# A change to a kernel

A Trainium2 kernel in raw Bass. Each change is traced through the code before it is run; then its result is given, and at the end why.

## The inputs

From the reference program:

~~~python
D_MODEL = 1024
BATCH = 1
SEQ = 256
DEPTH = 1
CONV_A_WIDTH = 512
CONV_A_K = 3
DN_HEADS = 8
DN_DK = 128
DN_DV = 128
DN_CONV_K = 5
CHUNK = 64
DN_QK = DN_HEADS * DN_DK
DN_VW = DN_HEADS * DN_DV
N_BRANCH = 2
D_FF = 2816
N_MOD = 9
EPS = 1e-6
SPLIT_SIZES = (
    CONV_A_WIDTH,
    CONV_A_WIDTH,
    CONV_A_WIDTH,
    2 * DN_QK + DN_VW,
    DN_VW,
    4 * DN_HEADS,
    N_BRANCH * D_MODEL,
)
IN_COLS = sum(SPLIT_SIZES)
SPLIT_OFFSETS = tuple(int(v) for v in np.cumsum(SPLIT_SIZES)[:-1])
DEPTH_2 = 2
N_MIXERS = 2
N_ATTN_LAYERS = (DEPTH_2 + 1) // 2
N_MLSTM_LAYERS = DEPTH_2 // 2
DA_HEADS = 8
DA_HEAD_DIM = 64
DA_V_DIM = 2 * DA_HEAD_DIM
DA_PROJ = 3 * DA_HEADS * 2 * DA_HEAD_DIM
Q_BLOCK = 128
REL_BUCKETS = 32
REL_MAX_DIST = 128
ML_HEADS = 4
ML_V_DIM = D_MODEL // ML_HEADS
ML_QK_DIM = ML_V_DIM // 2
ML_CHUNK = 64
CONV_WIDTH = 4
ML_QK_WIDTH = 2 * ML_HEADS * ML_QK_DIM
ML_V_WIDTH = ML_HEADS * ML_V_DIM
D_FF_2 = 4 * D_MODEL
_drawn_inputs = setup_inputs
def setup_inputs(seed=0):
    out = dict(first_inputs(seed))
    for name, value in second_inputs(seed + 1).items():
        if name != "x":
            out[name + "_2"] = value
    return out
def setup_inputs(seed=0):
    import zlib
    import numpy as np
    out = dict(_drawn_inputs(seed))
    spreads = {}
    factors = {'norm_ffn1': 4.169,
     'dn_norm': 8.0,
     'norm_ffn2': 7.014,
     'attn_lambda_q1_2': 8.0,
     'mlstm_norm_2': 2.844,
     'mlstm_b_i_2': 64.0,
     'mlstm_conv_b_2': 33.446,
     'mlstm_head_norm_2': 3.848}
    for name, (base, spread) in spreads.items():
        noise = np.random.default_rng([zlib.crc32(name.encode()), seed]).standard_normal(out[name].shape)
        drawn = base * np.exp(spread * noise) if base else spread * noise
        out[name] = __import__('jax').numpy.asarray(drawn.astype(out[name].dtype))
    for name, factor in factors.items():
        out[name] = (out[name] * factor).astype(out[name].dtype)
    return out
~~~

## The kernel

This version passes the check below. Parts that the changes do not touch are left out, as marked.

~~~python
from contextlib import ExitStack
import concourse.bass as bass
import numpy as np
from concourse import mybir
F32 = mybir.dt.float32
F32R = mybir.dt.float32r
ALU = mybir.AluOpType
ACT = mybir.ActivationFunctionType
AX = mybir.AxisListType
P = 128
S = 256
D = 1024
# ... lines 13 to 19 left out
CH = 64
# ... lines 21 to 29 left out
HALVES = 4
NRM = dict(ffn1=0, mix=8, ffn2=16, final=24, attn=32, mlstm=40, mlp=48, final2=64)
# ... lines 32 to 37 left out
def constants():
    r = np.arange(P)
    half, loc = r // CH, r % CH
    same = (half[:, None] == half[None, :])
    fwd = same & (loc[:, None] <= loc[None, :])
    bwd = same & (loc[:, None] >= loc[None, :])
    low = (half == 0)
# ... lines 45 to 47 left out
    def compact(m):
        return np.stack([m[t, half[t] * CH + i] for t in range(P)])
# ... lines 50 to 78 left out
    after = np.where(k[None, :] >= q[:, None], 0.0, NEG)
# ... lines 80 to 101 left out
class Plan:
    def __init__(self):
        self.slab, self.slabs, self.loads, self.sums, self.key = {}, [], [], {}, []
        self.uses, self.due = [0, 0, 0, 0], []
        self.shared, self.seen = {}, {0: 0, 1: 0, 10: 0}
    def weight(self, key, w, k0, nk, col, wide=False):
        self.slab[key] = len(self.slabs)
# ... lines 109 to 111 left out
        self.loads += self.due
        self.due = []
    def group(self, *key):
        if key[0] in ("ada", "mod") and key[1] in APART:
            b = 5 if key[0] == "ada" else 6
            at = b - 4
        elif key[0] in PAIRED:
            b, at = (10, 13)[self.uses[3] % 2], 0
            if b == 10:
                self.share(key, {0: (self.uses[0] + 1) // 2, 1: self.uses[0] // 2})
            self.sums[key] = (b, self.uses[3] // 2)
            self.uses[3] += 1
            return
        else:
            b, at = self.uses[0] % 2, 0
            self.share(key, {10: (self.uses[3] + 1) // 2})
        self.sums[key] = (b, self.uses[at] if at else self.uses[0] // 2)
        self.uses[at] += 1
# ... lines 130 to 132 left out
    def ada(self, p, late=True, halves=(0, 1)):
        parts = [("ada", 2 * p + a) for a in halves]
        if late:
            self.due += parts
        else:
            self.loads += parts
        if p not in BY_VECTOR:
            self.group("ada", p)
    def bank(self, *key):
        return self.sums[key]
def make_plan(A):
    plan = Plan()
    w_in = A["w_in"][0]
    for p in (2, 3):
# ... lines 147 to 155 stand in the diff
            plan.group(name, j)
    def ffn(name, up, down):
        ups, downs, mods = ADA[name]
        for i in range(11):
            for t in range(2):
                plan.weight((name, i, t), up, 0, 8, i * SLAB + t * FF)
                plan.group(name, i, t)
            if i in ups:
                plan.ada(ups[i], halves=(0,))
            if i - 1 in ups:
                plan.ada(ups[i - 1], halves=(1,))
            if i - 2 in ups:
                plan.group("mod", ups[i - 2])
            if name == "f2" and i == 0:
                plan.group("mod", 16)
        for g in range(4):
            for q in range(3):
                plan.weight((name + "d", g, q), down, 8 * q, min(8, KF - 8 * q), g * SLAB)
            plan.group(name + "d", g)
            if g in downs:
                plan.ada(downs[g])
            if g in mods:
                plan.group("mod", mods[g])
        if 4 in mods:
            plan.group("mod", mods[4])
    def mlp(name, w1, w2):
        columns(name, w1, 16)
        for g in range(4):
            for q in range(4):
# ... lines 185 to 193 stand in the diff
            plan.group(kind, key)
        elif kind == "ada":
            plan.ada(key)
        elif kind == "mod":
            plan.group("mod", key)
        elif kind == "row":
            pass
        elif kind == "ya":
            plan.weight((kind, key), A["w_a_out"][0], 0, 4, key * 2 * SLAB, True)
            plan.group("ya", key, 0)
            plan.group("ya", key, 1)
        else:
            first = {"b": 0, "c": 512, "v": 1024, "z": 4608, "ga": 5664, "gb": 6688}[kind]
            plan.weight((kind, key), w_in, 0, 8, first + key * SLAB)
            plan.group(kind, key)
    columns("wb", A["w_b_out"][0], 4)
    columns("wo", A["w_out"][0], 4)
    plan.ada(16)
    ffn("f2", A["w_ffn2_up"][0], A["w_ffn2_down"][0])
    for j in AQKV:
        plan.weight(("aqkv", j), A["attn_w_in_2"][0], 0, 8, j * SLAB)
        plan.group("aqkv", j)
    for part in range(2):
        for j in range(2):
            plan.weight(("ao", part, j), A["attn_w_out_2"][0], 4 * part, 4, 2 * j * SLAB, True)
            plan.group("ao", part, j, 0)
            plan.group("ao", part, j, 1)
    mlp("m0", A["mlp_w1_2"][0], A["mlp_w2_2"][0])
    for kind, j in MSLABS:
        plan.weight((kind, j), A["mlstm_w_in_2"][0], 0, 8, (j if kind == "mqk" else 4 + j) * SLAB)
        plan.group(kind, j)
    columns("mo", A["mlstm_w_out_2"][0], 4)
    mlp("m1", A["mlp_w1_2"][1], A["mlp_w2_2"][1])
    return plan
ADA = {"f1": ({0: 4, 2: 5, 4: 6, 6: 7, 8: 8}, {0: 9, 1: 10, 2: 11, 3: 12}, {1: 9, 2: 10, 3: 11, 4: 12}),
       "f2": ({1: 17}, {}, {})}
BY_VECTOR = (4, 5, 6, 7, 8, 17)
BY_TENSOR = (2, 3, 0, 1, 9, 10, 11, 12, 13, 14, 15, 16)
MSLABS = ([("mqk", 0), ("mqk", 2), ("mvo", 0), ("mqk", 1), ("mvo", 1), ("mqk", 3)]
          + [("mvo", j) for j in range(2, 8)])
MSILU = (0, 2, 1, 3)
# ... lines 235 to 241 stand in the diff
    out = []
    for i, item in enumerate(items):
        out += [("mod", p) for j, p in pairs.items() if i == j + 3]
        out.append(item)
        out += [("row", p) for j, p in pairs.items() if i == j + 1]
        out += [("ada", p) for j, p in pairs.items() if i == j]
    return out
FIRST = [("qkv", (0, 0)), ("z", 0), ("qkv", (0, 1)), ("z", 1)] + [("qkv", (0, j)) for j in range(2, 6)]
FILL = with_ada([("c", 0), ("c", 1)] + [("qkv", (1, j)) for j in range(6)]
# ... lines 251 to 259 left out
def build(nc, A, out):
# ... lines 261 to 264 left out
    plan = make_plan(A)
# ... lines 266 to 269 left out
    with ctx:
# ... lines 271 to 460 left out
        NORMS = ["ffn1", "mix", "ffn2", "attn", "mlp0", "mlstm", "mlp1", "final2"]
        SPLIT = NORMS[:-1]
        LATE = NORMS[3:]
        MID = {"f1": 0, "f2": 11, "m0": 22, "m1": 38}
        @block.sync
        def _(sp):
            def load(i):
                kind, n = plan.loads[i]
                r = i % SLOTS
                if i >= SLOTS:
                    before, m = plan.loads[i - SLOTS]
                    if before == "ada":
# ... lines 473 to 475 left out
                        else:
                            sp.wait_ge(s("ada_sums"), 2 * BY_TENSOR.index(p) + a + 1)
# ... lines 478 to 481 left out
                if kind == "ada":
# ... lines 483 to 524 left out
        def _(pool):
            pool.memset(cpad, 0.0).then_inc(s("cpad_zero"), 1)
            for n in range(LAST + 1):
                for h in ((0, 1) if by_pool(n) else (1,)):
                    src, k = raw_half(n, h)
                    half = (2 * n + h) % HALVES
                    pool.wait_ge(hi_ready, 2 * n + h + 1)
                    for kt in range(k):
                        pool.tensor_tensor(w_lo[half][:, kt, :], src[:, kt, :], w_hi[half][:, kt, :].bitcast(F32),
# ... lines 534 to 545 left out
        def _(pe):
            def open_bank(*key):
                b, before = plan.bank(*key)
                if before:
                    pe.wait_ge(bank_free[b], before)
                for other, n in plan.shared.get(key, ()):
                    pe.wait_ge(bank_free[other], n)
                return b
            def ada_sums(p, halves=(0, 1)):
                b = open_bank("ada", p) if 0 in halves else plan.bank("ada", p)[0]
                for a in halves:
                    r = arrived(pe, ("ada", 2 * p + a))
                    for k in range(4):
                        mm = pe.matmul(bank(b)[32 * k:32 * k + 32, :], cpad[:, 4 * a + k, :], raw4[r][:, k, :],
                                       start=(a == 0), stop=(a == 1), skip_group_check=True)
                    mm.then_inc(s("ada_sums"), 1)
            def mod_sums(p):
                if p in BY_VECTOR:
                    pe.wait_ge(s("row_sums"), 2 * BY_VECTOR.index(p) + 2)
                else:
                    b, before = plan.bank("ada", p)
                    pe.wait_ge(bank_free[b], before + 1)
                b = open_bank("mod", p)
                for q in range(4):
# ... lines 570 to 576 stand in the diff
                ks = range(0, 4) if wide else kparts(nk)[h]
                if h == 0:
# ... lines 579 to 584 stand in the diff
                        pe.wait_ge(ready[0], ready[1] + (k0 + kt) // ready[2] + 1)
                    x, y = (w[i][:, kt - ks.start, m * P:(m + 1) * P] for w in (w_hi, w_lo))
                    z = hl(k0 + kt)
                    if b >= 10:
                        o = bank(b - 10 + m)
                        pe.matmul(two(b - 10 + m), x, z, start=(first and kt == ks.start), stop=False,
                                  skip_group_check=True)
                        mm = pe.matmul(o[:, 0:S], y, z[:, 0, :], start=False, stop=(last and kt == ks.stop - 1),
                                       skip_group_check=True)
                        continue
                    for q, (a, c) in enumerate(((x, 0), (x, 1), (y, 0))):
                        mm = pe.matmul(bank(b)[:, m * S:(m + 1) * S], a, z[c] if type(z) is tuple else z[:, c, :],
                                       start=(first and m == 0 and kt == ks.start and q == 0),
                                       stop=(last and kt == ks.stop - 1 and q == 2), skip_group_check=True)
                mm.then_inc(halves_done, 1)
            U, MIDS = (lambda k: u_hl[:, k]), (lambda k: mid_hl[:, :, k])
            MH = lambda k: (m_hl[0][:, k, :], m_hl[1][:, k, :])
            def slab(key, group, hl, q=0, nq=1, ready=None):
                n = plan.slab[key]
                b = open_bank(*group) if q == 0 else plan.bank(*group)[0]
                half(n, 0, b, hl, q == 0, False, ready)
# ... lines 606 to 611 stand in the diff
            def squares(norm, tiles=(0, 1, 6, 7)):
                v = NORMS.index(norm)
                if 0 in tiles:
                    pe.wait_ge(s("sum_ready"), v + 1)
                for k in (0, 1) if norm in LATE[:-1] else tiles:
                    if k == 6:
                        pe.wait_ge(s("sq_ready"), 4 * v + 4)
                    last = k == (1 if norm in LATE[:-1] else 7)
                    if norm == "final2":
                        for t in range(2):
                            mm = pe.matmul(bank(2)[:, t:t + 1], uf[:, k, t * P:(t + 1) * P], cs("ones")[:, 0:1],
                                           start=(k == 0 and t == 0), stop=last, skip_group_check=True)
                        continue
                    mm = pe.matmul(bank(2)[:, 0:S], cs("ones"), uf[:, k, :], start=(k == 0), stop=last,
                                   skip_group_check=True)
                    if norm == "attn":
                        mm = pe.matmul(bank(2)[:, S:2 * S], cs("ones"), sq2[0][:, k, :], start=False, stop=last,
                                       skip_group_check=True)
                if 6 in tiles:
                    mm.then_inc(s("ss_ready"), 1)
            def ffn(name, norm, then):
                ups, downs, mods = ADA[name]
# ... lines 634 to 640 stand in the diff
                        mod_sums(16)
                for g in range(4):
                    for q in range(3):
                        slab((name + "d", g, q), (name + "d", g), MIDS, q, 3, (s("mid_ready"), MID[name], 2))
                    if g in mods:
# ... lines 646 to 655 stand in the diff
                for j in range(n):
                    slab((name, j), (name, j), hl, ready=ready if j == 0 else None)
                    if due and j == 0:
                        squares(due)
                if pair:
                    squares(then, (0, 1))
                    ada_sums(pair, (0,))
                    squares(then, (6, 7))
                    ada_sums(pair, (1,))
            def turned_out(c):
# ... lines 666 to 672 left out
            def mlp(name, norm, then):
                columns(name, 16, U, u_ready(norm), due=norm)
                for g in range(4):
                    for q in range(4):
                        slab((name + "d", g, q), (name + "d", g), MIDS, q, 4, (s("mid_ready"), MID[name], 2))
                    if g and then == "final2":
                        turned_out(g - 1)
            pe.wait_ge(s("c_ready"), 1)
            ada_sums(2)
            pe.wait_ge(s("consts_in"), 16)
            pe.wait_ge(s("x_in"), 16)
            for k in range(KD):
                for t in range(2):
                    mm = pe.transpose(bank(3 + k // 2)[:, (k % 2) * S + t * P:(k % 2) * S + (t + 1) * P],
# ... lines 687 to 707 stand in the diff
                    if kind == "ada":
                        ada_sums(key)
                    elif kind == "mod":
                        mod_sums(key)
                    elif kind == "row":
                        pass
                    elif kind == "ya":
                        for h in range(2):
                            b = open_bank("ya", key, h)
                            pe.wait_ge(s("ya_ready"), 2)
                            half(plan.slab[(kind, key)], h, b, lambda k: ya_hl[:, k], True, True)
                            yield
                    else:
                        b = open_bank(kind, key)
                        first = u_ready("mix") if (kind, key) == FIRST[0] else None
                        for h in range(2):
                            half(plan.slab[(kind, key)], h, b, U, h == 0, h == 1, first)
                            yield
            def mixer():
                pieces = fill_pieces(FIRST + FILL)
# ... lines 728 to 736 stand in the diff
                    if i == 9:
                        mod_sums(13)
                for b, key in ((5, ("ada", 13)), (6, ("mod", 13))):
                    pe.wait_ge(bank_free[b], plan.bank(*key)[1] + 1)
                for hh in range(2):
                    def fill(place):
                        for _ in range(FILLS[hh].get(place, 0)):
                            next(pieces)
                    delta(hh, fill)
                for _ in pieces:
                    pass
                follow.next("d_dp")
                columns("wb", 4, U, (s("yb_ready"), 0, 4))
                columns("wo", 4, (lambda k: mg_hl[:, k]), (s("mg_ready"), 0, 2), then="ffn2", pair=16)
            def gates():
                pe.wait_ge(s("wba_in"), 16)
                pe.wait_ge(s("uf_full"), 1)
                for p in range(2):
                    for side, rows in enumerate(SIDES):
                        c = 3 - p if side else p
                        for kt in range(KD):
                            mm = pe.matmul(bank(3)[rows, 32 * p:32 * p + 32], uf[:, kt, c * CH:(c + 1) * CH],
                                           wba[:, kt, :], start=(kt == 0), stop=(kt == KD - 1))
# ... lines 760 to 894 left out
            def attention():
# ... lines 896 to 995 left out
                for i, j in enumerate(AQKV):
                    b = open_bank("aqkv", j)
                    for h in range(2):
                        half(plan.slab[("aqkv", j)], h, b, U, h == 0, h == 1, u_ready("attn") if i == 0 else None)
                        after(2 * i + h)
                    if i == 0:
                        squares("attn")
                for part in range(2):
                    for c in range(4):
                        b = open_bank("ao", part, c // 2, c % 2)
                        half(plan.slab[("ao", part, c // 2)], c % 2, b, lambda k: a_hl[k // 4][:, k % 4], True, True,
# ... lines 1007 to 1009 left out
            def mlstm():
                def gates():
                    pe.wait_ge(s("wg_ready"), 1)
                    for kt in range(KD):
                        for g in range(2):
                            mm = pe.matmul(bank(3)[32 * g:32 * g + 4, 0:S], wg2g[:, kt, 4 * g:4 * g + 4], hT[:, kt, :],
                                           start=(kt == 0), stop=(kt == KD - 1))
# ... lines 1017 to 1078 left out
                def after(t):
                    if t == 1:
                        squares("mlstm")
# ... lines 1082 to 1110 left out
                    elif t == 20:
                        turned(1)
                    elif t == 22:
                        turned(2)
                    elif t == 23:
                        turned(3)
                for i, key in enumerate(MSLABS):
                    b = open_bank(*key)
                    for h in range(2):
# ... lines 1120 to 1129 stand in the diff
            attention()
            mlp("m0", "mlp0", "mlstm")
            mlstm()
            mlp("m1", "mlp1", "final2")
            squares("final2")
            turned_out(3)
        @block.scalar
        def _(act):
            chain = Chain(act, s("act_order"))
            link = chain.link
            def split_hi(n, h):
                if n > LAST:
                    return
                t = 2 * n + h
                if h == 0:
                    arrived(act, ("weight", n))
                if t >= HALVES:
                    act.wait_ge(halves_done, t - HALVES + 1)
                src, k = raw_half(n, h)
                act.copy(w_hi[t % HALVES][:, 0:k, :], src).then_inc(hi_ready, 1)
            def ahead(n):
                split_hi(n + 1, 0)
                split_hi(n + 1, 1)
# ... lines 1153 to 1160 left out
            def row_out(p):
                b, before = plan.bank("ada", p)
                act.wait_ge(s("ada_sums"), 2 * BY_TENSOR.index(p) + 2)
                if turn(p) >= 2:
                    act.wait_ge(s("mod_sums"), turn(p) - 1)
                act.copy(row_at(p), bank(b)).then_inc(bank_free[b], 1)
            def table(f):
                act.activation(act_mark, cc[:, 1:2], f)
            def norm(name):
                v = NORMS.index(name)
                act.wait_ge(s("ss_ready"), v + 1)
                act.activation(rms, bank(2)[:, 0:S], ACT.Sqrt, scale=1.0 / D, bias=cc[:, 0:1]).then_inc(s("rms_ready"), 1)
                if name in LATE:
# ... lines 1174 to 1186 stand in the diff
                    act.wait_ge(s("uf_ready"), first + k + 1)
                    act.activation(u_hi[:, k, :], uf[:, k, :], ACT.Identity, bias=mod_at(shift)[:, k:k + 1])\
                        .then_inc(s("u_hi_ready"), 1)
            def fresh(name, key, c):
                b, before = plan.bank(*key)
                act.wait_ge(bank_free[b], before + 1)
                g = gain_at(name)
                for k in (2 * c, 2 * c + 1):
                    op = act.activation((hg if name == "final2" else u_hi)[:, k, :], hT[:, k, :], ACT.Copy, scale=g[:, k:k + 1])
                op.then_inc(s("hg_ready" if name == "final2" else "u_hi_ready"), 1 if name == "final2" else 2)
# ... lines 1197 to 1205 left out
            def ffn(name, norm_name, then):
                ups, downs, mods = ADA[name]
                if name == "f1":
# ... lines 1209 to 1215 left out
                for i in range(11):
                    a, b = (name, i, 0), (name, i, 1)
                    if a != ("f2", 0, 0):
# ... lines 1219 to 1223 left out
                    ba, before_a = plan.bank(*a)
                    act.wait_ge(bank_free[ba], before_a + 1)
                    act.activation(sil, mt2, ACT.Silu).then_inc(s("sil_ready"), 1)
                    low_out(b)
                mid(10)
                table(ACT.Sqrt)
                for g in range(4):
                    for q in range(3):
                        ahead(plan.slab[(name + "d", g, q)])
                        if q == 0 and g - 1 in downs:
# ... lines 1234 to 1244 stand in the diff
                b, _ = plan.bank(*key)
                filled(key)
                op = act.copy(dst, two(b)) if f is None else act.activation(dst, two(b), f)
                op.then_inc(bank_free[b], 1)
            act.dma_start(cact, A["c"].rearrange("a (k p) -> p (a k)", p=P)).then_inc(s("c_in"), 16)
            act.dma_start(x_tm, A["x"][0].rearrange("(t p) d -> p t d", p=P)).then_inc(s("x_in"), 16)
            rows = []
            for n, a in (("ffn1", A["norm_ffn1"][0]), ("mix", A["norm_mix"][0]), ("ffn2", A["norm_ffn2"][0]),
                         ("final", A["norm_final"]), ("attn", A["attn_norm_2"][0]), ("mlstm", A["mlstm_norm_2"][0]),
                         ("final2", A["final_norm_2"])):
# ... lines 1255 to 1268 left out
            act.wait_ge(s("cpad_zero"), 1)
            act.activation(cpad[:, :, 0:1], cact[:, :, None], ACT.Silu).then_inc(s("c_ready"), 1)
            for j, r, n, a in rows[4:]:
                act.dma_start(prow[r:r + n, j, :], a).then_inc(s("params_in"), 16)
            act.dma_start(onehot, A["consts2"][:, 0:384]).then_inc(s("bias_in"), 16)
            act.dma_start(relt[0:BUCKETS, :], A["rel_bias_2"]).then_inc(s("bias_in"), 16)
            act.wait_ge(s("cc_set"), 1)
            table(ACT.Sqrt)
            row_out(2)
# ... lines 1278 to 1288 stand in the diff
                act.wait_ge(s("conv_done"), n + 1)
                t = 8 * (j // 2) + HG * hh + 2 * (j % 2)
                for p in range(2):
                    x = cacc[n % 2].rearrange("q k (c t) -> q k c t", c=4)[:, :, p:4 - p:3 - 2 * p, :]
                    y = qkv[:, t:t + 2, p * P:(p + 1) * P]
                    op = act.activation(y.rearrange("q k (c t) -> q k c t", c=2), x, ACT.Silu)
                op.then_inc(s("silu_done"), 1)
            def take(kind, key, after):
                if kind == "qkv":
# ... lines 1298 to 1327 left out
            def fill_pieces(items):
                before, after = None, None
                for kind, key in items:
                    if kind in ("ada", "row", "mod"):
                        if kind == "row":
                            row_out(key)
                        continue
                    n = plan.slab[(kind, key)]
                    if (kind, key) != FIRST[0]:
                        split_hi(n + 1, 0)
# ... lines 1338 to 1341 left out
                    if (kind, key) != FIRST[0]:
                        split_hi(n + 1, 1)
# ... lines 1344 to 1350 left out
            def mixer():
                norm("mix")
                act.wait_ge(s("pads_zero"), 1)
                act.wait_ge(s("abc_in"), 64)
                pieces = fill_pieces(FIRST + FILL)
                for i in range(HEADSTART):
                    next(pieces)
                    if i == 0:
                        act.wait_ge(s("u_ready"), 8 * SPLIT.index("mix") + 8)
                        for k in range(KD):
                            op = act.activation(uf[:, k, :], uf[:, k, :], ACT.Identity, bias=mod_at(3)[:, k:k + 1])
                        op.then_inc(s("uf_full"), 1)
                    if i == 1:
                        act.dma_start(bias_row[0].rearrange("(h c) -> h c", h=8), brow).then_inc(s("brow_out"), 16)
# ... lines 1365 to 1370 stand in the diff
                                       bank(3)[:, 0:64].rearrange("p (a b) -> p a b", a=2)[:, :, 0:16], ACT.Sigmoid)\
                            .then_inc(s("beta_ready"), 1)
                        act.activation(tk(TE, 16), abc[:, 0:2, :].rearrange("p a b -> p (a b)"), ACT.Exp)\
                            .then_inc(s("a_exps"), 1)
                        act.wait_ge(s("a_lam"), 1)
                        act.activation(lam[:, 2:4], lam[:, 0:2], ACT.Exp).then_inc(s("a_elam"), 1)
                        act.wait_ge(s("sp_abs"), 1)
                        link(act.activation(tk(TAB), tk(TAB), ACT.Exp, scale=-1.0))
                        act.activation(tk(TAB), tk(TAB), ACT.Ln, bias=cc[:, 2:3]).then_inc(s("sp_ln"), 1)
# ... lines 1380 to 1406 left out
                ahead(plan.slab[("f2", 0, 0)])
# ... lines 1408 to 1487 left out
            def attention():
# ... lines 1489 to 1586 left out
                for c in range(4):
                    if c in (1, 2):
                        split_hi(first + 16, c - 1)
# ... lines 1590 to 1678 left out
            ffn("f1", "ffn1", "mix")
            mixer()
            ffn("f2", "ffn2", "attn")
# ... lines 1682 to 1693 left out
        def _(dve):
# ... lines 1695 to 1701 left out
            def ahead(n):
                if n >= LAST or by_pool(n + 1):
                    return
                src, k = raw_half(n + 1, 0)
                half = (2 * n + 2) % HALVES
                dve.wait_ge(hi_ready, 2 * n + 3)
                dve.tensor_tensor(w_lo[half][:, 0:k, :], src, w_hi[half][:, 0:k, :].bitcast(F32), sub)\
                    .then_inc(low_ready(n + 1, 0)[0], 1)
            def filled(key):
                dve.wait_ge(halves_done, 2 * plan.slab[key] + 2)
            def mod_out(p):
                b, before = plan.bank("mod", p)
                dve.wait_ge(s("mod_sums"), turn(p) + 1)
                dve.tensor_tensor(modc[:, 4 * p:4 * p + 4], bank(b)[:, 0:4], prm[:, B_ADA + 4 * p:B_ADA + 4 * p + 4], add)\
                    .then_inc(bank_free[b], 1)
                dve.wait_ge(bank_free[b], before + 1)
            def rows(p, a):
                done = 2 * BY_VECTOR.index(p) + a
                r = arrived(dve, ("ada", 2 * p + a))
                if a == 0:
                    dve.wait_ge(s("mod_sums"), turn(p) - 1)
# ... lines 1723 to 1737 left out
            def summed(name, c):
                if c == 0 or c == 3 and name not in LATE[:-1]:
# ... lines 1740 to 1744 left out
                if c == (3 if name in LATE[:-1] else 2):
# ... lines 1746 to 1748 left out
            MODS = {"ffn1": 0, "mix": 3, "ffn2": 6}
# ... lines 1750 to 1755 left out
            def root(name):
                dve.wait_ge(s("rms_ready"), [n for n in NORMS if not n.startswith("mlp")].index(name) + 1)
                link(dve.reciprocal(rstd, rms))
            def low(name, c):
                dve.wait_ge(s("u_hi_ready"), 8 * SPLIT.index(name) + 2 * c + 2)
                g = gain_at(name)
                for k in (2 * c, 2 * c + 1):
                    op = dve.scalar_tensor_tensor(u_lo[:, k, :], hT[:, k, :], g[:, k:k + 1], u_hi[:, k, :].bitcast(F32), mul, sub)
                op.then_inc(s("u_ready"), 2)
            def scaled(g, k):
                dve.scalar_tensor_tensor(uf[:, k, :], hT[:, k, :], g[:, k:k + 1], rstd, mul, mul).then_inc(s("uf_ready"), 1)
            def shifted_low(name, k):
                dve.wait_ge(s("u_hi_ready"), 8 * SPLIT.index(name) + k + 1)
                dve.scalar_tensor_tensor(u_lo[:, k, :], uf[:, k, :], mod_at(MODS[name])[:, k:k + 1],
# ... lines 1770 to 1782 stand in the diff
            def total(key, dst):
                b, before = plan.bank(*key)
                dve.wait_ge(s(f"low_out{b}"), before_ups(key) + 1)
                for m in range(2):
                    op = dve.tensor_tensor(dst[:, m, :], two(b - 10 + m)[:, 0, :], lowp[b != 10][:, m, :], add)
                op.then_inc(bank_free[b], 1)
                dve.wait_ge(bank_free[b], before + 1)
            def residual(key, c, then, gate=None, factor=None):
                b, before = plan.bank(*key)
# ... lines 1792 to 1805 left out
                            x = two(b - 10 + m)[:, part, :]
                            op = dve.scalar_tensor_tensor(hT[:, k, :], x, gate[:, k:k + 1], hT[:, k, :], mul, add)
                        if part == 0:
                            link(op)
                op.then_inc(bank_free[b], 1)
                dve.wait_ge(bank_free[b], before + 1)
                if then not in LATE or then == "final2":
                    square(c)
            def ffn(name, norm_name, gate, then):
# ... lines 1815 to 1820 stand in the diff
                def mid_low(i):
                    dve.wait_ge(s("mid_hi_ready"), MID[name] + i + 1)
                    sl = slice(2 * i, 2 * i + 2)
                    dve.tensor_tensor(mid_lo[:, sl, :], mt, mid_hi[:, sl, :].bitcast(F32), sub)\
                        .then_inc(s("mid_ready"), 1)
                for i in range(11):
                    a, b = (name, i, 0), (name, i, 1)
                    row = rows(ups[i - 1], 1) if i - 1 in ups else rows(ups[i], 0) if i in ups else iter(())
                    if a != ("f2", 0, 0):
# ... lines 1830 to 1838 left out
                    dve.wait_ge(s("sil_ready"), {"f1": 0, "f2": 11}[name] + i + 1)
                    dve.tensor_tensor(mt, sil, sil2, mul).then_inc(s("mid_f"), 1)
                    next(row, None)
                    if i - 2 in ups:
                        mod_out(ups[i - 2])
                    if name == "f2" and i == 1:
                        mod_out(16)
                mid_low(10)
                link(dve.tensor_scalar(gcol[:, KD:2 * KD], mod_at(gate), 0.5, None, mul))
                for g in range(4):
                    for q in range(3):
                        ahead(plan.slab[(name + "d", g, q)])
                        if q == 1 and g - 1 in mods:
                            mod_out(mods[g - 1])
                        if q == 1 and g and then in LATE:
# ... lines 1854 to 1858 left out
                if then in LATE:
                    low(then, 3)
                if 3 in mods:
                    mod_out(mods[3])
            for c in range(4):
                dve.wait_ge(s("x_T"), c + 1)
                op = dve.tensor_copy(hT[:, 2 * c:2 * c + 2, :], two(3 + c))
            link(op)
            for c in range(4):
                square(c)
            for c in (1, 2):
                summed("ffn1", c)
            dve.wait_ge(s("prm_T"), 1)
            dve.tensor_copy(prm[:, 0:ROWS1], bank(7)[:, 0:ROWS1])
            dve.tensor_copy(prm[:, P:P + ROWS2], bank(7)[:, P:P + ROWS2])
# ... lines 1874 to 1886 stand in the diff
                if low is not None:
                    ya_low(low)
                if kind == "ya":
                    ya_out(key, 1)
                    return None
                b, before = plan.bank(kind, key)
                if kind == "qkv":
                    hh, j = key
                    n = 6 * hh + j
# ... lines 1896 to 1942 left out
            def fill_pieces(items):
                before, low, due, rest = None, None, None, None
                for kind, key in items:
                    if kind in ("ada", "row", "mod"):
                        if kind == "mod":
                            due = key
                        continue
                    if (kind, key) != FIRST[0]:
# ... lines 1951 to 1967 left out
                    if due is not None:
                        mod_out(due)
                        due = None
# ... lines 1971 to 1979 left out
            def mixer():
                dve.wait_ge(s("consts_rest"), 16)
                norm("mix")
                mod_out(12)
# ... lines 1984 to 1990 left out
                pieces = fill_pieces(FIRST + FILL)
                for i in range(HEADSTART):
# ... lines 1993 to 2006 left out
                    if i == 12:
                        mod_out(13)
# ... lines 2009 to 2031 left out
                for j in range(4):
                    ahead(plan.slab[("wo", j)])
                    if j > 1:
                        summed("ffn2", j - 1)
                    filled(("wo", j))
                    residual(("wo", j), j, "ffn2", mod_at(5))
            def gates():
# ... lines 2039 to 2048 left out
                for src, dst in ((TG, TGN), (TB, TBN)):
                    for side, rows in enumerate(SIDES):
# ... lines 2051 to 2054 left out
                        last = dve.tensor_copy(y[:, 3, :], x[:, 0, 1 - side, :])
                last.then_inc(s("g_ready"), 1)
# ... lines 2057 to 2363 left out
            def mlstm():
# ... lines 2365 to 2405 left out
                    dve.tensor_tensor(x[:, 0:S], rowp, cs2("after"), add)
                    dve.tensor_tensor(x[:, S:S + P], rowp[:, P:S], cs2("after")[:, 0:P], add).then_inc(s("m_d"), 1)
# ... lines 2408 to 2457 left out
                root("mlstm")
# ... lines 2459 to 2507 left out
            ffn("f1", "ffn1", 2, "mix")
            mixer()
            ffn("f2", "ffn2", 8, "attn")
# ... lines 2511 to 2540 left out
~~~

## The check

Each version is built for the chip and then run in the instruction-level simulator with its race detector on. The run must end, and the outputs must be finite and agree with the reference within bounds. A version can fail by a data race, a semaphore race, a deadlock, NaN or inf, wrong values, a read of memory that it has not written, or a refusal by the build. The simulator fills memory that was never written with NaN and refuses most reads of bytes that still belong to an earlier tile.

## Change 1, to the kernel above

~~~diff
--- before.py
+++ after.py
@@ -147,9 +147,11 @@
         plan.ada(p, False)
     for p in (2, 3):
         plan.group("mod", p)
-    for p in (0, 1):
-        plan.ada(p, False)
-        plan.group("mod", p)
+    plan.ada(0, False)
+    plan.group("mod", 0)
+    plan.ada(1, False, halves=(0,))
+    plan.due = [("ada", 3)]
+    plan.group("mod", 1)
     def columns(name, w, n, col=0):
         for j in range(n):
             plan.weight((name, j), w, 0, 8, col + j * SLAB)
@@ -185,9 +187,10 @@
                 plan.weight((name + "d", g, q), w2, 8 * q, 8, g * SLAB)
             plan.group(name + "d", g)
     ffn("f1", A["w_ffn1_up"][0], A["w_ffn1_down"][0])
-    plan.ada(13)
-    plan.group("mod", 13)
     for kind, key in FIRST + FILL:
+        if (kind, key) == FIRST[1]:
+            plan.ada(13)
+            plan.group("mod", 13)
         if kind == "qkv":
             hh, j = key
             plan.weight((kind, key), w_in, 0, 8, 1536 + 1024 * (j // 2) + 512 * hh + SLAB * (j % 2))
@@ -235,7 +238,7 @@
 MT = (7, 2, 4, 3)
 AQKV = [0, 4, 1, 5, 8, 9, 2, 6, 3, 7, 10, 11]
 PAIRED = ("f1", "f1d", "f2", "f2d", "m0", "m1")
-APART = (4, 5, 6, 7, 8, 9, 10, 11, 12, 13, 16, 17)
+APART = (1, 4, 5, 6, 7, 8, 9, 10, 11, 12, 13, 16, 17)
 def turn(p):
     return (p + 2) % 4 if p < 4 else p
 def with_ada(items, pairs):
@@ -570,7 +573,7 @@
                     mm = pe.matmul(bank(b)[:, q:q + 1], row_at(p)[:, q * P:(q + 1) * P], cs("ones")[:, 0:1],
                                    start=True, stop=True, skip_group_check=True)
                 mm.then_inc(s("mod_sums"), 1)
-            def half(n, h, b, hl, first, last, ready=None):
+            def half(n, h, b, hl, first, last, ready=None, between={}):
                 w, k0, nk, col, wide = plan.slabs[n]
                 i = (2 * n + h) % HALVES
                 sem, count = low_ready(n, h)
@@ -579,6 +582,8 @@
                     pe.wait_ge(sem, count)
                 by_tile = ready and ready[2] == 1
                 for m, kt in [(m, kt) for kt in ks for m in range(2)] if by_tile else [(m, kt) for m in range(2) for kt in ks]:
+                    if m == 0 and kt in between:
+                        between[kt]()
                     if m == 0 and h:
                         pe.wait_ge(sem, count - (ks.stop - 1 - kt))
                     if m == 0 and ready and kt % ready[2] == 0:
@@ -606,6 +611,13 @@
                 half(n, 1, b, hl, False, q == nq - 1, ready)
             def u_ready(norm):
                 return s("u_ready"), 8 * SPLIT.index(norm), 1
+            def first_slab(ready):
+                n = plan.slab[("f1", 0, 0)]
+                b = open_bank("f1", 0, 0)
+                between = {1: lambda: ada_sums(1, (1,)), 3: lambda: mod_sums(1)}
+                half(n, 0, b, U, True, False, ready, between)
+                warm(1)
+                half(n, 1, b, U, False, True, ready)
             def warm(n):
                 for _ in range(n):
                     pe.matmul(bank(7), cs("ident"), cst[:, 0:512], start=True, stop=True, skip_group_check=True)
@@ -634,7 +646,10 @@
                 ready = u_ready(norm)
                 for i in range(11):
                     for t in range(2):
-                        slab((name, i, t), (name, i, t), U, ready=ready if i == 0 else None)
+                        if (name, i, t) == ("f1", 0, 0):
+                            first_slab(ready)
+                        else:
+                            slab((name, i, t), (name, i, t), U, ready=ready if i == 0 else None)
                     if i - 2 in ups:
                         mod_sums(ups[i - 2])
                     if name == "f2" and i == 0:
@@ -646,10 +661,11 @@
                         mod_sums(mods[g])
                     if g == 3 and then not in LATE:
                         squares(then, (0, 1))
-                    if g in downs:
+                        ada_sums(downs[g], (0,))
+                        squares(then, (6, 7))
+                        ada_sums(downs[g], (1,))
+                    elif g in downs:
                         ada_sums(downs[g])
-                if then not in LATE:
-                    squares(then, (6, 7))
                 if 4 in mods:
                     mod_sums(mods[4])
             def columns(name, n, hl, ready=None, then=None, due=None, pair=None):
@@ -687,21 +703,24 @@
                                       x_tm[:, t, k * P:(k + 1) * P], cs("ident"))
                 if k % 2:
                     mm.then_inc(s("x_T"), 1)
-            ada_sums(3)
-            squares("ffn1")
+            ada_sums(3, (0,))
+            warm(2)
+            ada_sums(3, (1,))
             pe.wait_ge(s("params_in"), 16 * NPAR)
             for j, rows in enumerate((ROWS1, ROWS2, ROWS3)):
                 mm = pe.transpose(bank(7)[:, j * P:j * P + rows], prow[0:rows, j, :], cs("ident")[0:rows, 0:rows])
             mm.then_inc(s("prm_T"), 1)
             mod_sums(2)
+            squares("ffn1")
             mod_sums(3)
+            ada_sums(0)
             pe.wait_ge(s("bias_in"), 32)
             pe.wait_ge(s("mask_row"), 1)
             pe.matmul(bank(6)[0:8, 0:384], relt[0:BUCKETS + 1, :], onehot[0:BUCKETS + 1, :], start=True, stop=True)\
                 .then_inc(s("brow_ps"), 1)
-            for p in range(2):
-                ada_sums(p)
-                mod_sums(p)
+            mod_sums(0)
+            ada_sums(1, (0,))
+            warm(2)
             follow = Follow(pe, s)
             def fill_pieces(items):
                 for kind, key in items:
@@ -728,9 +747,11 @@
                 pe.wait_ge(s("consts_rest"), 16)
                 for i in range(HEADSTART):
                     next(pieces)
+                    if i == 1:
+                        ada_sums(13)
                     if i == 3:
                         gates()
-                    if i == 5:
+                    if i == 6:
                         spread(0)
                     if i == 7:
                         gate_sums()
@@ -1120,10 +1141,8 @@
                         half(plan.slab[key], h, b, U, h == 0, h == 1, u_ready("mlstm") if i == 0 else None)
                         after(2 * i + h)
                 columns("mo", 4, lambda k: MH(k), (s("m_ready"), 0, 2), then="mlp1")
-            warm(4)
             ffn("f1", "ffn1", "mix")
-            ada_sums(13)
-            warm(2)
+            warm(1)
             mixer()
             warm(3)
             ffn("f2", "ffn2", "attn")
@@ -1174,13 +1193,18 @@
                     return
                 if name == "ffn2":
                     row_out(16)
+                if name == "mix":
+                    row_out(12)
                 shifted(name)
                 if name == "mix":
-                    row_out(13)
+                    ahead(plan.slab[FIRST[0]])
             def shifted(name):
                 first = 8 * SPLIT.index(name)
                 shift = {"ffn1": 0, "mix": 3, "ffn2": 6}[name]
                 for k in range(KD):
+                    if name == "ffn1" and k == 4:
+                        row_out(1)
+                        split_hi(0, 1)
                     if name == "ffn1" and k % 4 == 0:
                         b, before = plan.bank("mod", k // 4)
                         act.wait_ge(bank_free[b], before + 1)
@@ -1234,11 +1258,6 @@
                             row_out(downs[g - 1])
                         if q == 1 and g and then in LATE:
                             fresh(then, (name + "d", g - 1), g - 1)
-                if then == "mix":
-                    split_hi(plan.slab[FIRST[0]] + 1, 0)
-                    split_hi(plan.slab[FIRST[0]] + 1, 1)
-                if 3 in downs:
-                    row_out(downs[3])
                 if then in LATE:
                     fresh(then, (name + "d", 3), 3)
             def evict(key, dst, f=None):
@@ -1278,11 +1297,10 @@
             row_out(3)
             act.wait_ge(s("ss_ready"), 1)
             act.activation(rms, bank(2)[:, 0:S], ACT.Sqrt, scale=1.0 / D, bias=cc[:, 0:1]).then_inc(s("rms_ready"), 1)
+            row_out(0)
             act.wait_ge(s("brow_ps"), 1)
             link(act.copy(brow, bank(6)[0:8, 0:384]))
-            row_out(0)
-            row_out(1)
-            ahead(-1)
+            split_hi(0, 0)
             follow = Follow(act, s)
             def silu(hh, j):
                 n = 6 * hh + j
@@ -1365,6 +1383,8 @@
                     if i == 9:
                         act.wait_ge(s("brow_out"), 16)
                         act.dma_start(bias_dram, bias_row.broadcast_to([P, 8 * 384])).then_inc(s("bias_copies"), 16)
+                    if i == 2:
+                        row_out(13)
                     if i == 3:
                         act.wait_ge(s("ba_ps"), 1)
                         act.activation(tk(TB).rearrange("p (a b) -> p a b", a=2),
@@ -1770,13 +1790,16 @@
                                          u_hi[:, k, :].bitcast(F32), add, sub).then_inc(s("u_ready"), 1)
             def norm(name):
                 g = gains(name)
-                ahead(plan.slab[FIRST[0] if name == "mix" else ("f2", 0, 0)])
+                if name == "ffn2":
+                    ahead(plan.slab[("f2", 0, 0)])
                 root(name)
                 for k in range(KD):
                     scaled(g, k)
                     if k:
                         shifted_low(name, k - 1)
                 shifted_low(name, KD - 1)
+                if name == "mix":
+                    ahead(plan.slab[FIRST[0]])
             def before_ups(key):
                 b, n = plan.bank(*key)
                 return sum(1 for k, v in plan.sums.items() if v[0] == b and v[1] < n and not k[0].endswith("d"))
@@ -1815,6 +1838,8 @@
                 ups, downs, mods = ADA[name]
                 if name == "f1":
                     for k in range(KD):
+                        if k == 4:
+                            mod_out(1)
                         shifted_low(norm_name, k)
                 else:
                     norm(norm_name)
@@ -1874,13 +1899,12 @@
             link(dve.tensor_copy(prm[:, 2 * P:2 * P + ROWS3], bank(7)[:, 2 * P:2 * P + ROWS3]))
             dve.tensor_tensor(gain_at("attn"), prm[:, NRM["final"]:NRM["final"] + KD], prm[:, NRM["attn"]:NRM["attn"] + KD], mul)
             mod_out(2)
+            root("ffn1")
             mod_out(3)
             g = gains("ffn1")
-            root("ffn1")
             for k in range(KD):
                 scaled(g, k)
             mod_out(0)
-            mod_out(1)
             ahead(-1)
             follow = Follow(dve, s)
             def take(kind, key, low):
~~~

### Trace

1. Hunks in order.
 - Plan start: ada 1 is loaded in halves; its second half is put in `plan.due`.
 - Plan: ada/mod 13 move to just before `FIRST[1]`.
 - `APART` gains 1: ada 1 uses bank 5, mod 1 bank 6.
 - PE `half` gains `between`; `first_slab` is new.
 - PE `ffn`: first slab, and ada 12 is split around `squares`.
 - PE start reordered, with warms in bank 7.
 - PE mixer: `ada_sums(13)` at i=1, `spread(0)` at i=6; warms trimmed.
 - ACT: `row_out(12)`, `row_out(1)`, `row_out(0)` and `row_out(13)` move; splits of weight 0 and of `FIRST[1]` move.
 - DVE: `mod_out(1)` at k=4, `root("ffn1")` before `gains`, mix's `ahead` last.

2. Bank counts. Default groups run ada2 (0,0), ada3 (1,0), mod2 (0,1), mod3 (1,1), ada0 (0,2), mod0 (1,2). `uses[0]` is 6 instead of 8, so the parity of later banks is kept. `("f1",0,0)` takes bank 10 and shares {0: 3, 1: 3}. Bank 0 is freed by `row_out(2)`, `mod_out(2)`, `row_out(0)`: 3. Bank 1 by `row_out(3)`, `mod_out(3)`, `mod_out(0)`: 3. The counts agree. PE opens the groups in that same order.

3. Load order. The list is ada 4,5,6,7,0,1,2, then weight 0, then ada 3, because `weight` appends `due` after its own entry. The release wait for ada 3 is `2 * BY_TENSOR.index(1) + 1 + 1` = 8, and PE reaches 7 with half 0 and 8 with half 1. Weight 0 sits just ahead of ada 3, so only a one-slot ring could make ada 3 wait for it; the code reads several slots ahead.

4. Could the new use of bank 5 hit the x transposes? `transpose(bank(3 + k // 2)` fills banks 3 to 6, and ada 1 opens bank 5 with `before` = 0, hence no wait. DVE reads them in `tensor_copy(hT..., two(3 + c))`. PE passes `ada_sums(0)` first, which waits for `bank_free[0]` >= 2, set by `mod_out(2)`, after the copies and `link(op)` on DVE. Closed.

5. Bank 6 holds brow. `mod_sums(1)` opens it with `before` = 0. It first waits for `bank_free[5]` >= 1, from `row_out(1)` on ACT, which stands after `link(act.copy(brow, bank(6)...))`. The read of brow is complete by then. Closed.

6. Bank 7 and the warms. `warm(2)` inside ada 3 precedes the parameter transposes on PE, and the Trainium skill's TensorE page has matmuls completing in program order. `warm(2)` after ada 1's half comes after `ada_sums(0)`, whose wait needs `mod_out(2)`, later than all three `prm` copies out of bank 7; the last is linked. The warm operands need `consts_in`, waited for before the transposes; the old `warm(4)` stood before the mixer's `consts_rest` wait too. Its printed waits named nothing further.

7. Startup cycle? PE: ada 2, transposes, ada 3, prm, mod 2 (needs `row_out(2)`), squares (DVE sums need only `x_T`), mod 3 (needs `row_out(3)`, which precedes the `ss_ready` wait on ACT), ada 0. DVE: `mod_out(2)`, `root` (needs ACT's rms, which needs squares), `mod_out(3)` needing `mod_sums` 2. PE's mod 3 needs nothing of `root`. ACT: rms, `row_out(0)` at `ada_sums` 6, brow copy. PE issues ada 0 before brow and mod 0 after it; mod 0 needs only `row_out(0)` and `mod_out(3)`. No cycle.

8. First slab. ACT does `split_hi(0, 0)`, `hi_ready` = 1; DVE `ahead(-1)` waits for 2·(-1)+3 = 1, if it owns that half; otherwise pool waits for 1 also. ACT k=0..3 writes `u_hi`, DVE gives `u_ready` 1..4. PE kt=0 needs 1; at kt=1 `ada_sums` becomes 8. ACT at k=4 runs `row_out(1)`: 8 met, `mod_sums` >= 2 met. PE kt=2 needs `u_ready` 3, available from k=0..2. Before kt=3, `mod_sums(1)` waits only for `row_out(1)`. DVE at k=4 waits for `mod_sums` 4 and frees bank 6, and ACT then passes its wait for mod 1. `split_hi(0, 1)` comes before that wait, so half 1 also gets its data. No edge returns. Closed.

9. Accumulation across the insertion. The open group is in banks 0 and 1; the inserts write banks 5 and 6. Ada 1's half 0 used `start` on each 32-partition quadrant of bank 5, and nothing else touches bank 5 before half 1 adds. By the has_written rules of the Trainium skill's PSUM page, the sum is kept. `mm` in `half` is local, so `halves_done` still goes on the half's last matmul.

10. Values of modulation: the ffn1 scale comes from parts 2 and 3, finished before `gains`. Shift columns 4..7 come from part 1, and both engines reach k=4 only after `mod_out(1)`; DVE waits for its own `bank_free[6]`. Columns 0..3 are other bytes.

11. `root` before `gains`: `link` on `reciprocal` orders rstd. Before, that link also covered the result of `gains` on DVE; now `scaled` follows `gains` directly. The Trainium skill's VectorE page warns that a same-engine read-after-write needs a semaphore. Whether `gains` links its last operation is in left-out lines 1750 to 1755. This cannot be closed; the printed code links such results elsewhere, as at `gcol`.

12. End of f1. PE g=3: mod 11 needs `row_out(11)` (ACT g=3, q=0) and `mod_out(10)` (DVE g=3, q=1). Then squares, ada 12 first half, squares (6,7), second half. ACT `norm("mix")` gets `ss_ready`, then `row_out(12)`, with `mod_sums` >= 11 already given by mod 10. PE `mod_sums(12)` follows from that and from DVE's `mod_out(11)`. For f2, `then` is in LATE and `downs` is empty, so `downs[g]` is not indexed.

13. Mix weights. `FIRST[0]` is split by the last f1d `ahead`; n+1 is split after `shifted`, and DVE's matching `ahead` is now last in `norm`, so DVE does not wait for ACT's split while ACT waits for `uf_ready`. This removes a cycle that the old DVE position would have made.

14. Ada 13: loads run `FIRST[0]`, ada 24, 25, `FIRST[1]`, ada 26, 27. PE uses 26 and 27 after both halves of `FIRST[0]`; bank 5 is free by `row_out(12)`. ACT's `row_out(13)` at i=2 needs `mod_sums` 12, already issued. PE `mod_sums(13)` at i=9 and DVE at i=12 follow.

15. `spread(0)` at i=6: PE must open the bank of item 3 first, needing item 1 evicted. Its consumers' waits are in left-out lines, so only the printed part closes: `gate_sums` at 7 still follows it.

16. Weighing: every printed count and bank closes. The riskiest new access is `mod_sums(1)` into bank 6, closed by the wait for `bank_free[5]` after the linked brow copy. The unseen end of `gains` and the consumers of `spread` remain as modest risk. The forecast is a pass.

Verdict before the run: it passes the check (chance of passing: 77 in 100).

### Result

The version passed the check. It also gave the right result on a Trainium2 chip.

## Why change 1 passed

A near version deadlocked:

~~~text
DeadlockException: Deadlock detected!
simulate(): machine quiescent with 18 timeline(s) still parked — deadlock:
  core 0 I-13821: parked on SemWait { wait: SyncWait { sync_type: semaphore, id: 113, ant_name: Some("ada_sums"), wait_mode: sem_ge_imm, wait_value: Some(8), wait_reg: None }, receive_overhead_ns: 4 }
  core 0 I-15978: parked on SemWait { wait: SyncWait { sync_type: semaphore, id: 135, ant_name: Some("mod_sums"), wait_mode: sem_ge_imm, wait_value: Some(4), wait_reg: None }, receive_overhead_ns: 7 }
[cut]
~~~

From that version to this one:

~~~diff
--- before.py
+++ after.py
@@ -239,5 +239,5 @@
 AQKV = [0, 4, 1, 5, 8, 9, 2, 6, 3, 7, 10, 11]
 PAIRED = ("f1", "f1d", "f2", "f2d", "m0", "m1")
-APART = (4, 5, 6, 7, 8, 9, 10, 11, 12, 13, 16, 17)
+APART = (1, 4, 5, 6, 7, 8, 9, 10, 11, 12, 13, 16, 17)
 def turn(p):
     return (p + 2) % 4 if p < 4 else p
~~~

The place most easily broken is the entry to `first_slab`: `open_bank("f1", 0, 0)` runs before the `between` calls that finish ada 1 and issue mod 1. That group takes bank 10 and shares banks 0 and 1, so PE waits for their release counts. With 1 in `APART`, ada 1 goes to bank 5 and mod 1 to bank 6. `uses[0]` is then 6, and the share is {0: 3, 1: 3}. `row_out(2)`, `mod_out(2)` and `row_out(0)` meet the first count; `row_out(3)`, `mod_out(3)` and `mod_out(0)` meet the second. None of them needs the postponed work.

Without it, ada 1 is (0, 3), mod 1 is (1, 3), and both shares become 4. Bank 0's fourth release is `row_out(1)`, which needs `ada_sums` 8; bank 1's is `mod_out(1)`, which needs `mod_sums` 4. PE would issue both only after `open_bank` returns. The message shows exactly those two waits, 8 and 4. That they are ACT's and DVE's, and that PE is parked on a bank release, is likely, since the message is cut. The rule comes from the code: a wait must not need a release that depends on work its own queue issues later. The simulator run passed, and the chip run, reported separately, was right.

The trace in hindsight. The forecast was right. Step 2 decided it: "`("f1",0,0)` takes bank 10 and shares {0: 3, 1: 3}", each count met before the inserts. Step 8 carried the rest, with `ada_sums` 8 and `mod_sums` 4 falling inside the slab. Step 16 named the bank 6 access as riskiest, though the near version failed at the shared-bank count of step 2; what would happen without `APART`'s new entry was not worked out. Step 3's "several slots ahead" rested on an unprinted `SLOTS`. Step 11's doubt on `gains` and step 15's on the consumers of `spread(0)` rested on left-out lines; the pass shows no fault there in the runs made, without showing which line gives the order.

To carry over. When part of a startup computation is moved inside a later group that shares its banks, recount the releases that group's `open_bank` demands and check that none depends on the moved part.
